# A change to a kernel

A Trainium2 kernel in raw Bass. Each change is traced through the code before it is run; then its result is given, and at the end why.

## The inputs

From the reference program:

~~~python
D_MODEL = 1024
BATCH = 1
SEQ = 256
DEPTH = 2
DEC_BATCH = 8
DEC_SEQ = 1
PAST_LEN = 1024
PAGE_SIZE = 128
N_POOL_LAYERS = (DEPTH + 1) // 2
N_NSA_LAYERS = DEPTH // 2
POOL_WINDOWS = (2, 4, 8, 16)
N_POOL_GROUPS = len(POOL_WINDOWS)
POOL_GROUP = D_MODEL // N_POOL_GROUPS
POOL_BUF = max(POOL_WINDOWS) - 1
N_HEADS = 16
HEAD_DIM = D_MODEL // N_HEADS
N_KV_HEADS = 4
GQA = N_HEADS // N_KV_HEADS
CMP_BLOCK = 32
SLC_BLOCK = 64
SLC_TOPK = 16
WINDOW = 512
Q_BLOCK = 64
N_BRANCH = 3
KV_W = N_KV_HEADS * HEAD_DIM
Q_W = N_HEADS * HEAD_DIM
NSA_IN_COLS = Q_W + 6 * KV_W + N_BRANCH * N_HEADS
FORCE_BONUS = 1000.0
D_FF = 3584
N_EXPERTS = 8
TOP_K = 2
EPS = 1e-6
NEG = -1e30
kernel_name = 'pool_nsa_hybrid_decode_step'
_drawn_inputs = setup_inputs
def setup_inputs(seed: int = 0) -> dict:
    key = jax.random.key(seed)
    k = jax.random.split(key, 24)
    f32 = jnp.float32
    n_pages = PAST_LEN // PAGE_SIZE
    n_used = DEC_BATCH * n_pages
    n_phys = n_used + n_used // 4
    win_buf = min(WINDOW, PAST_LEN)
    def nrm(kk, shape, s):
        return jax.random.normal(kk, shape, f32) * s
    page_table = jax.random.permutation(k[5], n_phys)[:n_used].astype(jnp.int32).reshape(DEC_BATCH, n_pages)
    return {
        'x_prompt': nrm(k[0], (BATCH, SEQ, D_MODEL), 1.0),
        'x_sample': nrm(k[1], (DEC_BATCH, DEC_SEQ, D_MODEL), 1.0),
        'state_pool': nrm(k[2], (N_POOL_LAYERS, DEC_BATCH, POOL_BUF, D_MODEL), 1.0),
        'cache_kv': nrm(k[3], (N_NSA_LAYERS, n_phys, PAGE_SIZE, 4, N_KV_HEADS, HEAD_DIM), 1.0),
        'state_win': nrm(k[4], (N_NSA_LAYERS, DEC_BATCH, win_buf, 2, N_KV_HEADS, HEAD_DIM), 1.0),
        'page_table': page_table,
        'norm_mix': 1.0 + nrm(k[6], (DEPTH, D_MODEL), 0.05),
        'w_pool': nrm(k[7], (N_POOL_LAYERS, N_POOL_GROUPS, POOL_GROUP, POOL_GROUP), POOL_GROUP ** -0.5),
        'pool_scale': 0.5 + nrm(k[8], (N_POOL_LAYERS, D_MODEL), 0.05),
        'w_nsa_in': nrm(k[9], (N_NSA_LAYERS, D_MODEL, NSA_IN_COLS), D_MODEL ** -0.5),
        'w_cmp_k': (1.0 + nrm(k[10], (N_NSA_LAYERS, CMP_BLOCK, N_KV_HEADS), 0.1)) / CMP_BLOCK,
        'w_cmp_v': (1.0 + nrm(k[11], (N_NSA_LAYERS, CMP_BLOCK, N_KV_HEADS), 0.1)) / CMP_BLOCK,
        'w_nsa_out': nrm(k[12], (N_NSA_LAYERS, Q_W, D_MODEL), Q_W ** -0.5),
        'norm_ffn': 1.0 + nrm(k[13], (DEPTH, D_MODEL), 0.05),
        'w_ffn_gate': nrm(k[14], (N_POOL_LAYERS, D_MODEL, D_FF), D_MODEL ** -0.5),
        'w_ffn_up': nrm(k[15], (N_POOL_LAYERS, D_MODEL, D_FF), D_MODEL ** -0.5),
        'w_ffn_down': nrm(k[16], (N_POOL_LAYERS, D_FF, D_MODEL), D_FF ** -0.5),
        'w_router': nrm(k[17], (N_NSA_LAYERS, D_MODEL, N_EXPERTS), D_MODEL ** -0.5),
        'w_moe_gate': nrm(k[18], (N_NSA_LAYERS, N_EXPERTS, D_MODEL, D_FF), D_MODEL ** -0.5),
        'w_moe_up': nrm(k[19], (N_NSA_LAYERS, N_EXPERTS, D_MODEL, D_FF), D_MODEL ** -0.5),
        'w_moe_down': nrm(k[20], (N_NSA_LAYERS, N_EXPERTS, D_FF, D_MODEL), D_FF ** -0.5),
        'norm_final': 1.0 + nrm(k[21], (D_MODEL,), 0.05),
    }
def setup_inputs(seed=0):
    import zlib
    import numpy as np
    out = dict(_drawn_inputs(seed))
    spreads = {}
    factors = {'w_cmp_k': 8.0, 'w_cmp_v': 6.163}
    for name, (base, spread) in spreads.items():
        noise = np.random.default_rng([zlib.crc32(name.encode()), seed]).standard_normal(out[name].shape)
        drawn = base * np.exp(spread * noise) if base else spread * noise
        out[name] = __import__('jax').numpy.asarray(drawn.astype(out[name].dtype))
    for name, factor in factors.items():
        out[name] = (out[name] * factor).astype(out[name].dtype)
    return out
~~~

## The kernel

This version passes the check below. Parts that the changes do not touch are left out, as marked.

~~~python
from contextlib import ExitStack
import numpy as np
import concourse.bass as bass
from concourse import mybir
F32 = mybir.dt.float32
I32 = mybir.dt.int32
U32 = mybir.dt.uint32
ALU = mybir.AluOpType
ACT = mybir.ActivationFunctionType
AX = mybir.AxisListType.X
P = 128
D = 1024
# ... lines 13 to 15 left out
T = TP + TS
EPS = 1e-6
NEG = -1e30
POOL_WINDOWS = (2, 4, 8, 16)
POOL_BUF = 15
NH, NKV, GQA, HD = 16, 4, 4, 64
KVW = NKV * HD
QW = NH * HD
PAST = 1024
PAGE = 128
NPAGE = PAST // PAGE
CMP = 32
NCMP_P = TP // CMP
NCMP_D = PAST // CMP
SLC = 64
NSLC_D = PAST // SLC
WIN = 512
FORCE = 1000.0
SCALE = HD ** -0.5
DFF = 3584
NE = 8
FG = 512
NG = DFF // FG
FS = FG // P
NSLOT = 7
TILE = NC * FG
TT = T // 3
CT = 32
NT = 3
# ... lines 45 to 51 stand in the diff
NTC = 3
MAXI = NE + 8
DENSE_TILES = 3 * NG
USES_BEFORE = 4
LOOP0 = NE - 1
GATE, UP, DOWN = range(3)
NK = 8
EXPERT_TILES = 3 * NK
PART_AT = (0, 2048)
PART_W = (512, 384)
PART_R = (4, 3)
HW = sum(PART_W)
SLOPES = np.exp2(-8.0 * np.arange(1, NH + 1, dtype=np.float32) / NH).astype(np.float32)
def constants():
    p = np.arange(P)
    f = np.float32
    out = {}
    out["ident"] = np.eye(P)
    out["ones"] = np.ones((P, P))
    t = np.arange(TP)[None, :]
    out["dist_p"] = np.where(t <= P + p[:, None], t - (P + p[:, None]), NEG)
    out["dist_d"] = np.broadcast_to(np.arange(PAST) - PAST, (P, PAST))
    mid = np.arange(NCMP_D) * CMP + (CMP - 1) / 2
    out["dist_c"] = np.broadcast_to(mid - PAST, (P, NCMP_D))
    out["slope"] = SLOPES[p % NH][:, None]
    i, n = np.arange(2)[None, :, None, None], np.arange(NCMP_P)[None, None, None, :]
# ... lines 78 to 94 left out
    out["before"] = p[:, None] < np.arange(TT)[None, :]
# ... lines 96 to 101 left out
    out["token"] = p[:, None] + TT * np.arange(NTC)[None, :]
# ... lines 103 to 111 left out
    before = np.zeros((P, TS))
# ... lines 113 to 140 left out
def build(nc, x_prompt, x_sample, state_pool, cache_kv, state_win, page_table, norm_mix, w_pool, pool_scale,
# ... lines 142 to 146 left out
    with ctx:
# ... lines 148 to 151 left out
        mm = nc.tensor.matmul
# ... lines 153 to 179 left out
        banks = ctx.enter_context(nc.psum_tensor("banks", [P, 8, 512], F32))
# ... lines 181 to 233 left out
        vcT = vcT_f.rearrange("p (b a n) -> p b a n", b=TS, a=2)
        kcT = kcT_f.rearrange("p (b a n) -> p b a n", b=TS, a=2)
        PR_f, PT_f = carve(ring[:, (Q_SLOT0 + 1) % NSLOT, :], 4 * 512, 4 * 512)
        odn = sc_w[:, 0:2 * KVW].rearrange("p (b n) -> p b n", b=2)
        PR = PR_f.rearrange("p (s r t) -> p s r t", s=4, r=2)
        PT = PT_f.rearrange("p (s t) -> p s t", s=4)
        pst = pst_f.rearrange("p (s n r) -> p s n r", s=4, n=4)
        NEG_MAX, SUM, INV_SUM, WEIGHT = range(4)
        vcn = [ring[:, b // 4, 3072 + KVW * (b % 4):3072 + KVW * (b % 4 + 1)] for b in range(TS)]
        PsT_f, PwT_f, PcT, PnT_f = carve(qz_f, 1024, 512, 128, 256)
        PsT = PsT_f.rearrange("p (c m) -> p c m", c=8)
        PwT = PwT_f.rearrange("p (c m) -> p c m", c=4)
        PnT = PnT_f.rearrange("p (r m) -> p r m", r=2)
        (_, xn_f, xe_f, msg_f, mh_f, ynat, Pm_f, Gm_f, GT, lg_f, l2_f, eq_f, oh1_f, oh2_f, sel_f, gate_f,
         posx_f, gx_f, one, ovr, items_f, xg) = carve(
            arena[:, :], NC * T, NTC * D, NC * CAP, NT * HW, NT * HW, D, NTC * CAP, NTC * CAP, T, 24, 24, 24,
            24, 24, 24, 24, NTC * NR * NE, NTC * NR * NE, 24, 328, 24, D)
        xn = xn_f.rearrange("p (j d) -> p j d", j=NTC)
        xe = xe_f.rearrange("p (c s) -> p c s", c=NC)
        msg = msg_f.rearrange("p (t n) -> p t n", t=NT)
        mh = mh_f.rearrange("p (t n) -> p t n", t=NT)
        Pm, Gm = (a.rearrange("p (j s) -> p j s", j=NTC) for a in (Pm_f, Gm_f))
        lg, l2, eq, oh1, oh2, sel, gate = (a.rearrange("p (j e) -> p j e", j=NTC)
                                           for a in (lg_f, l2_f, eq_f, oh1_f, oh2_f, sel_f, gate_f))
        posx, gx = (a.rearrange("p (j r e) -> p j r e", j=NTC, r=NR) for a in (posx_f, gx_f))
        posc, gxc = (a.rearrange("p (j c) -> p j c", j=NTC) for a in (posx_f, gx_f))
        yout = arena[:, 5952:5952 + NTC * D].rearrange("p (j d) -> p j d", j=NTC)
# ... lines 261 to 266 stand in the diff
        xw = arena[:, 5184:5184 + NC * T].rearrange("p (c t) -> p c t", c=NC)
        rs3 = sb("rs3", [P, NTC])
        items = sb("items", [1, MAXI + 1], I32)
        n_items = sb("n_items", [1, 1], I32)
        eps = sb("eps", [P, 1])
        consts_in, vecs_in, xin, xsin, states_in, wpool_in, band_in, small_in, wcmp_in = (
            sem(n) for n in ("consts_in", "vecs_in", "xin", "xsin", "states_in", "wpool_in", "band_in", "small_in",
                             "wcmp_in"))
        tile_in = [sem(f"tile_in{s}") for s in range(NK)]
        kp_in = {i: sem(f"kp_in{i}") for i in sorted(set(KPART_SLOT))}
        vb_in = {i: sem(f"vb_in{i}") for i in sorted(set(V_BUF))}
        stage_in = [sem(f"stage_in{i}") for i in range(3)]
        stored, rows_moved = sem("stored"), sem("rows_moved")
        g_in, rows_ready = sem("g_in"), sem("rows_ready")
        xt_ps, xt_act, xt_dve, tok_sums, tok_root, vec_ps, vec_sb, wkT_ps, wkT_sb, wb_ready = (
            sem(n) for n in ("xt_ps", "xt_act", "xt_dve", "tok_sums", "tok_root", "vec_ps", "vec_sb", "wkT_ps", "wkT_sb",
                             "wb_ready"))
        sq_ready, sq_added, ms_ready, rms_ready, h_ready = (sem(n) for n in (
            "sq_ready", "sq_added", "ms_ready", "rms_ready", "h_ready"))
        band_ready, pool_ps, pool_act, pool_dve, mixed, pool_added = (sem(n) for n in ("band_ready", "pool_ps", "pool_act", "pool_dve", "mixed", "pool_added"))
        gu_ps, silu_done, hid_done, down_ps, ffn_added = (sem(n) for n in (
            "gu_ps", "silu_done", "hid_done", "down_ps", "ffn_added"))
        proj_ps, gate_scaled, proj_dve, nat_ps, nat_act, nat_dve, gates_ps, gate_e, gates_ready = (sem(n) for n in (
            "proj_ps", "gate_scaled", "proj_dve", "nat_ps", "nat_act", "nat_dve", "gates_ps", "gate_e", "gates_ready"))
        qz_zero, qz_ready, cp_ready, vcp_ps, vcp_sb, rep_ps, vcz_ready, cs_ps, cs_in, cs_exp, cs_w, pcT_ps, pcT_sb = (
            sem(n) for n in ("qz_zero", "qz_ready", "cp_ready", "vcp_ps", "vcp_sb", "rep_ps", "vcz_ready", "cs_ps",
                             "cs_in", "cs_exp", "cs_w", "pcT_ps", "pcT_sb"))
# ... lines 294 to 303 left out
        P_ready, G_ready, xe_ps, xe_sb, tile_used, mgu_ps, msilu, mhid, mt_ps, mt_sb = (sem(n) for n in (
            "P_ready", "G_ready", "xe_ps", "xe_sb", "tile_used", "mgu_ps", "msilu", "mhid", "mt_ps", "mt_sb"))
        gt_ps, gt_sb, yn_sb, so_ps, so_added, yt_ps, y_ready, y_stored = (sem(n) for n in (
            "gt_ps", "gt_sb", "yn_sb", "so_ps", "so_added", "yt_ps", "y_ready",
# ... lines 308 to 330 left out
        def ffn_tile(wg, wu, wd, j):
            g, kind = divmod(j, 3)
# ... lines 333 to 337 left out
        def expert_view(kind, k):
            if kind != DOWN:
                return ring_f[:, 4 * HW * k:4 * HW * (k + 1)]
            part, q = divmod(k, 4)
# ... lines 342 to 344 left out
        def used(i, kind, k):
            return i * EXPERT_TILES + (kind * NK + k + 1)
        def tiles_before(i):
            if isinstance(i, int):
                return sum(ITEM_TILES[:i])
            return i * LT + (sum(ITEM_TILES[:LOOP0]) - LOOP0 * LT)
        def part_tiles_before(i):
            if isinstance(i, int):
                return 2 * sum(n - 1 for n in ITEM_TILES[:i])
            return i * (2 * (LT - 1)) + 2 * (sum(n - 1 for n in ITEM_TILES[:LOOP0]) - LOOP0 * (LT - 1))
        def moe_source(weights, kind, k):
# ... lines 356 to 358 left out
            part, q = divmod(k, 4)
# ... lines 360 to 369 left out
        def _(sp):
# ... lines 371 to 409 left out
            for t in range(DENSE_TILES + 5):
# ... lines 411 to 414 left out
                else:
                    g, kind = divmod(t - NSLOT, 3)
# ... lines 417 to 469 left out
            def expert_tile(i, kind, k, weights):
                if kind == UP:
                    sp.wait_ge(tile_used, used(i, GATE, k))
                elif kind == DOWN:
                    sp.wait_ge(tile_used, used(i, UP, min(k + 1, NK - 1)))
                elif not isinstance(i, int) or i > 0:
                    sp.wait_ge(tile_used, (i - 1) * EXPERT_TILES + (DOWN * NK + k + 1))
# ... lines 477 to 495 left out
            def chosen(i):
                return sp.value_load(items[0:1, i:i + 1] if isinstance(i, int) else items[0:1, bass.ds(i, 1)],
                                     min_val=0, max_val=NR * NE - 1)
            sp.wait_ge(table_ready, 1)
            for i in range(1, LOOP0):
                e = sp.snap(chosen(i) % NE, min_val=0, max_val=NE - 1)
                expert(i, [dyn(w, e) for w in (w_moe_gate, w_moe_up, w_moe_down)])
            count = sp.value_load(n_items[0:1, 0:1], min_val=NE, max_val=MAXI)
            with sp.Fori(LOOP0, count) as i:
# ... lines 505 to 507 left out
            for j in range(NTC):
                sp.wait_ge(y_ready, j + 1)
                n = min(TT, TP - j * TT)
                sp.dma_start(y_prompt[0, j * TT:j * TT + n], yout[0:n, j, :]).then_inc(y_stored, 16)
            sp.dma_start(y_sample.rearrange("b q d -> (b q) d"), yout[n:TT, NTC - 1, :]).then_inc(y_stored, 16)
            sp.wait_ge(y_stored, 16 * (NTC + 1))
            sp.wait_ge(stored, 16 * 10)
        @block.gpsimd
        def _(gp):
# ... lines 517 to 553 left out
            gp.wait_ge(xn_norm, NTC)
            gp.dma_start(h_rows.rearrange("(j p) d -> p j d", p=TT), xn[0:TT]).then_inc(stored, 16)
            def fetch_rows(i, nt):
                gp.wait_ge(rows_sb, i + 1)
                gp.wait_ge(xe_ps, i + 1)
                gp.indirect_dma_start(out=xg[0:CT * nt, :], out_offset=None, in_=h_rows,
                                      in_offset=bass.IndirectOffsetOnAxis(ap=rows_of[0:CT * nt, 0:1], axis=0)
                                      ).then_inc(xg_in, 16)
            gp.wait_ge(stored, 16 * 10)
            for i in range(LOOP0):
                fetch_rows(i, ITEM_TILES[i + 1])
            gp.wait_ge(xg_in, 16 * LOOP0)
            gp.dma_start(g_final[0:TT, :], bc(norm_final, 0, TT)).then_inc(xg_in, 16)
        @block.tensor
        def _(pe):
# ... lines 569 to 573 left out
            def keep_clock(n, bank):
                for _ in range(n):
                    mm(banks[:, bank, :], ones, cst[:, 0:512], start=True, stop=True)
# ... lines 577 to 590 left out
            for c in (1, 2, 3, 4, 5, 6, 7, 0):
# ... lines 592 to 597 left out
                mm(banks[:, c, 0:BAND0], x_nat[:, 0, c * P:(c + 1) * P], band[:, c // 2, 0:BAND0],
                   start=True, stop=False, skip_group_check=True)
            pe.wait_ge(band_ready, 3)
            pe.wait_ge(states_in, 16)
            def pool_chunk(c):
                mm(banks[:, c, P:TP], x_nat[:, 1, c * P:(c + 1) * P], band[:, c // 2, BAND0:BAND0 + P],
                   start=False, stop=False, skip_group_check=True)
                mm(banks[:, c, TP:T + TS], samp[:, c * P:(c + 1) * P], band[:, c // 2, BAND0 + P:],
                   start=False, stop=True, skip_group_check=True).then_inc(pool_ps, 1)
# ... lines 607 to 715 left out
            for w in range(9):
                j, quad = divmod(w, 3)
# ... lines 718 to 740 left out
            for r, kind in enumerate((KS_, KW_)):
                for a in range(2):
                    mm(banks[:, 3, TS * r:TS * (r + 1)], qa[:, a], zkv[:, 2 * kind + a, TP:T],
                       start=(r == 0 and a == 0), stop=(a == 1), skip_group_check=True)
# ... lines 745 to 754 left out
            def compressed_scores():
                pe.wait_ge(kc_act, 4)
                pe.wait_ge(kc_dve, 4)
                for j in range(2):
                    for a in range(2):
                        for i in range(4):
                            b, rows = 2 * i + j, slice(32 * i, 32 * (i + 1))
                            last = mm(banks[rows, 3, 32:32 + NCMP_D], qz[:, a, b, rows], kcT[:, b, a],
                                      start=False, stop=(j == 1 and a == 1), skip_group_check=True)
                last.then_inc(kc_used, 1)
            def key_round(r):
                p, a = divmod(r, 2)
# ... lines 767 to 774 left out
            def score_round(r):
                p, a = divmod(r, 2)
                j, piece = divmod(p, 3)
# ... lines 778 to 785 left out
                for i in range(4):
                    rows = slice(32 * i, 32 * (i + 1))
                    last = mm(banks[rows, piece, :], qz[:, a, 2 * i + j, rows], KT[:, r % 2, i], start=(j == 0 and a == 0),
                              stop=(j == 1 and a == 1), skip_group_check=True)
# ... lines 790 to 815 left out
            def where(pair):
                m, i = divmod(pair, 2)
                a, g = divmod(m, GQA)
# ... lines 819 to 842 left out
            def prompt_values(pair):
                m, a, g, i = where(pair)
                if i == 0:
                    if m >= 2:
                        pe.wait_ge(o_sb, m - 1)
                    mm(banks[:, m % 2, 0:TP], vcz[:, m], pcT, start=True, stop=False, skip_group_check=True)
                pe.wait_ge(pt_sb, 2 * pair + 2)
                for r, kind in enumerate((VS_, VW_)):
                    for t in range(i + 1):
                        for k2 in range(2):
# ... lines 853 to 855 left out
                            last = mm(banks[half, m % 2, i * P:(i + 1) * P], kvn[:, t, c0:c0 + HD],
                                      PT[:, (2 * pair + k2) % 4, at:at + P], start=False, stop=(r == 1 and t == i),
                                      skip_group_check=True)
# ... lines 859 to 889 left out
            for p in range(18):
                if p < 16:
                    prompt_scores(p)
                if p == 0:
                    keep_clock(7, 7)
# ... lines 895 to 919 left out
            def after_out(c):
# ... lines 921 to 923 left out
                for j in range(NTC):
                    last = mm(banks[0:TT, 7, NE * j:NE * (j + 1)], xw[:, c, j * TT:(j + 1) * TT], router[:, c, :],
                              start=(c == 0 and j == 0), stop=(c == NC - 1), skip_group_check=True)
# ... lines 927 to 935 left out
                for j in range(NTC):
                    last = tr(banks[0:TT, 1 + j, (c % 4) * P:(c % 4 + 1) * P], xw[:, c, j * TT:(j + 1) * TT], ident)
                if c % 4 == 3:
                    last.then_inc(xn_ps, 1)
            for c in range(NC):
                if c >= 3:
                    pe.wait_ge(wo_added, c - 2)
                for m in range(8):
                    a, g = divmod(m, GQA)
# ... lines 945 to 952 left out
            for j in range(NTC):
                last = tr(banks[0:TT, 0, j * P:(j + 1) * P], rms[:, j * TT:(j + 1) * TT], ident)
            last.then_inc(rt_ps, 1)
            keep_clock(2, 4)
            pe.wait_ge(sel_ready, 1)
            for j in range(NTC):
                for q in range(j + 1):
                    mm(banks[0:TT, 6, 32 + NE * j:32 + NE * (j + 1)],
                       K("before", TT) if q == j else ones[0:TT, 0:TT], sel[0:TT, q], start=(q == 0), stop=(q == j))
            for q in range(NTC):
                last = mm(banks[:, 6, 64:64 + NE], ones[0:TT, :], sel[0:TT, q], start=(q == 0), stop=(q == NTC - 1))
            last.then_inc(pos_ps, 1)
            def gather(nt):
                cap = CT * nt
                for c in range(NC):
                    for j in range(NTC):
                        last = mm(banks[:, 4 + c // 4, (c % 4) * cap:(c % 4 + 1) * cap],
                                  xn[0:TT, j, c * P:(c + 1) * P], Pm[0:TT, j, 0:cap], start=(j == 0), stop=(j == NTC - 1))
                last.then_inc(xe_ps, 1)
            def rows_of_next(i):
                pe.wait_ge(P_ready, i + 2)
                for j in range(NTC):
                    for t in range(LT):
                        for hf in range(2):
                            q = 2 * hf + t
                            last = mm(banks[CT * q:CT * (q + 1), 4, :], Pm[0:TT, j, CT * t:CT * (t + 1)],
                                      xn[0:TT, j, 512 * hf:512 * (hf + 1)], start=(j == 0), stop=(j == NTC - 1),
                                      skip_group_check=True)
                last.then_inc(xe_ps, 1)
            def turn_next(i):
                pe.wait_ge(rows_sb, i * 1 + 1)
                for b in range(4):
                    last = tr(banks[:, 5, P * b:P * (b + 1)], xg[:, P * b:P * (b + 1)], ident)
                last.then_inc(xe_ps, 1)
            def turn_rows(i, nt):
                cap = CT * nt
                pe.wait_ge(xg_in, i * 16 + 16)
                for c in range(NC):
                    last = tr(banks[:, 4 + c // 4, (c % 4) * cap:(c % 4 + 1) * cap],
                              xg[0:cap, c * P:(c + 1) * P], ident[0:cap, 0:cap])
                last.then_inc(xe_ps, 1)
            keep_clock(2, 4)
# ... lines 995 to 997 left out
            gather(ITEM_TILES[0])
            mm(banks[:, 7, :], ones, cst[:, 0:512], start=True, stop=True).then_inc(so_ps, NC)
            def products(kind, c, t, w):
                for part in range(2):
                    for q in range(4):
                        at = PART_AT[part] + PART_W[part] * q
                        last = mm(banks[CT * q:CT * (q + 1), 2 * t + part, 0:PART_W[part]], xe[:, c, CT * t:CT * (t + 1)],
                                  w[:, at:at + PART_W[part]], start=(c == 0), stop=(c == NC - 1), skip_group_check=True)
# ... lines 1006 to 1014 left out
            def gate_stage(i, first, nt, before):
# ... lines 1016 to 1018 left out
                for c in range(NC):
# ... lines 1020 to 1024 left out
                    last.then_inc(tile_used, 1)
                    if not first:
                        scatter(i - 1, before, c)
            def up_stage(i, first, nt, after):
                for c in range(NC):
# ... lines 1030 to 1038 left out
                    last.then_inc(tile_used, 1)
                    if c == 2:
# ... lines 1041 to 1043 left out
                        if isinstance(i, int):
                            pe.wait_ge(P_ready, i + 2)
                            for j in range(NTC):
                                last = mm(banks[0:CT * after, 6, 400:401], Pm[0:TT, j, 0:CT * after],
                                          K("token", TT)[:, j:j + 1], start=(j == 0), stop=(j == NTC - 1))
                        for j in range(NTC):
                            last = mm(banks[0:CT * nt, 7, j * TT:(j + 1) * TT], Gm[0:TT, j, 0:CT * nt], ident[0:TT, 0:TT],
                                      start=True, stop=True)
                        last.then_inc(gt_ps, 1)
                    if c == 3 and not isinstance(i, int):
                        rows_of_next(i)
            def down_products(k, nt, places):
                part, q4 = divmod(k, 4)
                w = expert_view(DOWN, k).rearrange("p (r n) -> p r n", n=D)
                for r in range(PART_R[part]):
                    for n in range(4 * places[0], 4 * places[1]):
                        place, q = divmod(n, 4)
                        t, h = (q % 2, 2 * (q // 2) + place) if place < 2 else (2, (q + 2) % 4)
                        at = PART_W[0] * part + P * r + CT * q4
                        last = mm(banks[CT * q:CT * (q + 1), 6 + place // 2, 256 * (place % 2):256 * (place % 2 + 1)],
                                  mh[:, t, at:at + CT], w[:, r, 256 * h:256 * (h + 1)],
                                  start=(k == 0 and r == 0 and place != 1), stop=(k == NK - 1 and r == PART_R[1] - 1),
                                  skip_group_check=True)
                return last
            def down_stage(i, nt, after):
                for t in range(nt):
                    if t or nt == 2:
# ... lines 1071 to 1077 stand in the diff
                    if k == 0 and nt == 3:
                        down_products(k, nt, (0, 2))
                        pe.wait_ge(mt_sb, tiles_before(i) + 3)
                        last = down_products(k, nt, (2, 3))
                    else:
                        last = down_products(k, nt, (0, nt))
                    last.then_inc(tile_used, 1)
                    if k == 3 and isinstance(i, int):
                        turn_rows(i, after)
                    if k == 3 and not isinstance(i, int):
                        turn_next(i)
                    if not isinstance(i, int) and k < 6:
                        if k == 5:
                            pe.wait_ge(xe_sb, i * 2 + 4)
# ... lines 1092 to 1099 stand in the diff
                    at = c * P + CT * q
                    last = mm(banks[CT * q:CT * (q + 1), 6 + c % 2, 0:T], ynat[0:CT * nt, at:at + CT], GT[0:CT * nt, :],
                              start=True, stop=True, skip_group_check=True)
                last.then_inc(so_ps, 1)
            def rows_of_x(w):
                j, hf = divmod(w, 2)
                for c in range(4):
                    mm(banks[0:TT, w, c * P:(c + 1) * P], xT[:, 4 * hf + c, j * TT:(j + 1) * TT], ident,
                       start=(c == 0), stop=(c == 3), skip_group_check=True)
            def item(i, first, nt, before, after):
                gate_stage(i, first, nt, before)
                up_stage(i, first, nt, after)
                down_stage(i, nt, after)
            for i in range(LOOP0):
                item(i, i == 0, ITEM_TILES[i], ITEM_TILES[i - 1], ITEM_TILES[i + 1])
            pe.wait_ge(table_ready, 1)
# ... lines 1116 to 1128 stand in the diff
            def squares(added, base, which):
                for c in which:
                    act.wait_ge(added, base + (c + 1))
                    fn(sq[:, c], xT[:, c], ACT.Square).then_inc(sq_ready, 1)
            def root(k, bank):
                act.wait_ge(ms_ready, k + 1)
                fn(rms[:, :], banks[:, bank, 0:T], ACT.Sqrt, bias=eps[:, 0:1], scale=1.0 / D).then_inc(rms_ready, 1)
            act.wait_ge(filled, 1)
            fn(tok_rms[:, 0:1], eps[:, 0:1], ACT.Sqrt)
            act.wait_ge(xin, 16)
            for j in range(3):
                R = slice(0, P if j < 2 else TS)
                if j == 2:
                    act.wait_ge(xsin, 16)
                if j:
                    act.wait_ge(tok_sums, j)
                fn(sq_out[R, :], x_nat[:, j, :] if j < 2 else samp[R, :], ACT.Square, accum_out=tok_ss[R, j:j + 1]
                   ).then_inc(tok_sums, 1)
                act.wait_ge(tok_sums, j + 1)
                fn(tok_rms[R, j:j + 1], tok_ss[R, j:j + 1], ACT.Sqrt, bias=eps[R, 0:1], scale=1.0 / D).then_inc(tok_root, 1)
            for c in range(5, NC):
                act.wait_ge(xt_ps, c + 1)
                nc.scalar.copy(xT[:, c], banks[:, c, 0:T]).then_inc(xt_act, 1)
            act.wait_ge(vec_sb, 1)
            for c in range(1, NC, 2):
                act.wait_ge(pool_ps, c + 1)
                fn(pl[:, c], banks[:, c, 0:T], ACT.Copy, scale=vecT[:, V_MIX0, c:c + 1]).then_inc(pool_act, 1)
# ... lines 1156 to 1159 left out
            for u in range(FS * NG):
# ... lines 1161 to 1163 left out
                fn(sg[:, u % 2], gate_x[:, :], ACT.Silu).then_inc(silu_done, 1)
            squares(ffn_added, NC * (NG - 1), range(NC))
            root(1, 7)
            for w in range(0, 9, 2):
                act.wait_ge(nat_ps, w + 1)
                j, quad = divmod(w, 3)
# ... lines 1170 to 1172 left out
            fn(gn[:, 0:2], banks[:, 5, 0:96].rearrange("p (j n) -> p j n", j=2), ACT.Exp, scale=-1.0)
            fn(gn[0:TS, 2], banks[0:TS, 5, 96:144], ACT.Exp, scale=-1.0).then_inc(gate_e, 1)
            act.wait_ge(xc_ps, 1)
            for dst, x in ((kcT, 0), (vcT, 1)):
                for hf in range(2):
                    v = banks[HD * hf:HD * (hf + 1), 0, :].rearrange("p (b n s a k) -> p b a n s k", b=4, n=16, s=2, a=2)
                    for k2 in range(2):
                        nc.scalar.copy(dst[HD * k2:HD * (k2 + 1), 0:4, :, 16 * hf:16 * (hf + 1)], v[:, :, :, :, x, k2]
                                       ).then_inc(kc_act, 1)
            for r in range(ROUNDS):
# ... lines 1183 to 1187 left out
                if r == 4:
                    act.wait_ge(cs_in, 1)
                    fn(pcp_f, pcp_f, ACT.Exp).then_inc(cs_exp, 1)
# ... lines 1191 to 1193 left out
            fn(sc_c, sc_c, ACT.Exp, bias=sm[:, 0:1], accum_out=sm[:, 3:4]).then_inc(dec_exp, 1)
# ... lines 1195 to 1199 left out
            fn(sc_s, sc_s, ACT.Exp, bias=sm[:, 1:2], accum_out=sm[:, 4:5])
            fn(sc_w, sc_w, ACT.Exp, bias=sm[:, 2:3], accum_out=sm[:, 5:6]).then_inc(dec_exp, 1)
# ... lines 1202 to 1207 left out
            for p in range(18):
                if p < 16:
                    width = P * (p % 2 + 1)
                    for n in (2 * p, 2 * p + 1):
                        act.wait_ge(ps_max, n + 1)
                        for r in range(2):
                            last = fn(PR[:, n % 4, r, 0:width], PR[:, n % 4, r, 0:width], ACT.Exp,
# ... lines 1215 to 1230 left out
            def rows_out(hf, j):
                nc.scalar.copy(xn[0:TT, j, 512 * hf:512 * (hf + 1)], banks[0:TT, 1 + j, :]).then_inc(xn_act, 1)
            for c in range(NC):
                act.wait_ge(wo_added, c + 1)
                fn(sq[:, c], xT[:, c], ACT.Square).then_inc(sq_ready, 1)
                if c == 5:
                    act.wait_ge(xn_ps, 1)
                    for j in range(NTC):
                        rows_out(0, j)
            act.wait_ge(ms_ready, 3)
            fn(rms[:, :], banks[:, 0, 0:T], ACT.Sqrt, bias=eps[:, 0:1], scale=1.0 / D).then_inc(rms_ready, 1)
            act.wait_ge(xn_ps, 2)
            for j in range(2):
                rows_out(1, j)
            act.wait_ge(top_gap, 1)
            fn(one[0:TT, 6:9], one[0:TT, 6:9], ACT.Exp).then_inc(top_exp, 1)
            def xe_copies(nt):
                cap = CT * nt
                for hf in range(2):
                    nc.scalar.copy(xe[:, 4 * hf:4 * hf + 4, 0:cap],
                                   banks[:, 4 + hf, 0:4 * cap].rearrange("p (c s) -> p c s", c=4)).then_inc(xe_sb, 1)
            act.wait_ge(xe_ps, 1)
            xe_copies(ITEM_TILES[0])
            def item(i, nt, after):
                for t in range(nt):
                    if t < nt - 1:
                        act.wait_ge(mgu_ps, part_tiles_before(i) + (t + 1))
                    else:
                        act.wait_ge(tile_used, used(i, GATE, NK - 1))
                    for part in range(2):
# ... lines 1261 to 1266 stand in the diff
                    nc.scalar.copy(rows_of[0:CT * after, :], banks[0:CT * after, 6, 400:401]).then_inc(rows_sb, 1)
                else:
                    act.wait_ge(xe_ps, i * 2 + (LOOP0 + 2 - 2 * LOOP0))
                    nc.scalar.copy(xg[:, 0:512], banks[:, 4, :]).then_inc(rows_sb, 1)
                for t in range(nt):
                    act.wait_ge(mt_ps, tiles_before(i) + (t + 1))
                    for part in range(2):
                        a = PART_W[0] * part
                        last = nc.scalar.copy(mh[:, t, a:a + PART_W[part]], banks[:, 2 * t + part, 0:PART_W[part]])
                    last.then_inc(mt_sb, 1)
                if isinstance(i, int):
                    act.wait_ge(xe_ps, i + 2)
                    xe_copies(after)
                else:
                    act.wait_ge(xe_ps, i * 2 + (LOOP0 + 3 - 2 * LOOP0))
                    turned = banks[:, 5, :].rearrange("p (c h s) -> p c h s", c=4, h=2)
                    for hf in range(2):
                        nc.scalar.copy(xe[:, 4 * hf:4 * hf + 4, 0:CT * LT], turned[:, :, hf]).then_inc(xe_sb, 1)
# ... lines 1285 to 1290 stand in the diff
                        last = nc.scalar.copy(ynat[64:96, 256 * h:256 * (h + 1)], banks[CT * q:CT * (q + 1), 7, 0:256])
                last.then_inc(yn_sb, 1)
            for i in range(LOOP0):
                item(i, ITEM_TILES[i], ITEM_TILES[i + 1])
            act.wait_ge(table_ready, 1)
# ... lines 1296 to 1302 stand in the diff
                   ).then_inc(sq_ready, 1)
                act.wait_ge(sq_ready, 3 * NC + j + 1)
                fn(y_rms[0:TT, j:j + 1], y_ss[0:TT, j:j + 1], ACT.Sqrt, bias=eps[0:TT, 0:1], scale=1.0 / D
                   ).then_inc(rms_ready, 1)
        @block.vector
        def _(dve):
            V = nc.vector
            tt, ts, stt, red = V.tensor_tensor, V.tensor_scalar, V.scalar_tensor_tensor, V.tensor_reduce
            step = Steps(dve, dve_steps)
            def inverse_root(k):
                dve.wait_ge(rms_ready, k + 1)
                step(V.reciprocal(rstd[:, :], rms[:, :]))
                step.settle()
            V.memset(eps[:, :], EPS).then_inc(filled, 1)
            V.memset(warm, 0.0).then_inc(filled, 1)
            step(V.memset(tok_rstd, 1.0))
            step.settle()
            def x_chunks(cs):
                for c in cs:
                    dve.wait_ge(xt_ps, c + 1)
                    V.tensor_copy(xT[:, c], banks[:, c, 0:T]).then_inc(xt_dve, 1)
            def scale_band(j, c0, c1):
                R = slice(0, P if j < 2 else TS)
                dve.wait_ge(tok_root, j + 1)
                step(V.reciprocal(tok_rstd[R, j:j + 1], tok_rms[R, j:j + 1]))
                step.settle()
# ... lines 1329 to 1450 left out
            for w in range(1, 9, 2):
                dve.wait_ge(nat_ps, w + 1)
                j, quad = divmod(w, 3)
# ... lines 1454 to 1507 left out
            def compressed_columns():
                dve.wait_ge(xc_ps, 2)
                for dst, x in ((kcT, 0), (vcT, 1)):
                    for hf in range(2):
                        v = banks[HD * hf:HD * (hf + 1), 1, :].rearrange("p (b n s a k) -> p b a n s k", b=4, n=16, s=2, a=2)
                        for k2 in range(2):
                            V.tensor_copy(dst[HD * k2:HD * (k2 + 1), 4:8, :, 16 * hf:16 * (hf + 1)], v[:, :, :, :, x, k2]
# ... lines 1515 to 1527 left out
            def head(n):
                m, r = divmod(n, 4)
                a, g = divmod(m, GQA)
                i, k2 = divmod(r, 2)
# ... lines 1532 to 1546 left out
            for hf in range(2):
                step(stt(sc_s[:, 512 * hf:512 * (hf + 1)], K("dist_d")[:, 512 * hf:512 * (hf + 1)], slope,
                         banks[:, hf, :], ALU.mult, ALU.add))
# ... lines 1550 to 1639 left out
            R = slice(0, TT)
# ... lines 1641 to 1643 left out
            step(V.tensor_copy(lg[R], banks[R, 7, 0:NTC * NE].rearrange("p (j e) -> p j e", j=NTC)))
            step.settle()
            order3 = bc(K("e_order", TT), 1, NTC)
# ... lines 1647 to 1666 left out
            step(V.reciprocal(rs3[R, :], banks[R, 0, 0:NTC * P].rearrange("p (j x) -> p j x", j=NTC)[:, :, 0]))
# ... lines 1668 to 1670 left out
            V.tensor_copy(xn[0:TT, 2, 512:1024], banks[0:TT, 3, :]).then_inc(xn_dve, 1)
# ... lines 1672 to 1682 left out
            step(stt(l2[R], banks[R, 6, 32:32 + NTC * NE].rearrange("p (j e) -> p j e", j=NTC), 1.0, sel[R], ALU.add,
                     ALU.mult))
            step.settle()
            step(ts(posx[R, :, 0], l2[R], -1.0, None, ALU.add))
            step.settle()
            def places(code, nt):
                cap = CT * nt
                for j in range(NTC):
                    last = ts(Pm[R, j, 0:cap], K("iota_s", TT)[:, 0:cap], posc[R, j, bass.ds(code, 1)], None, ALU.is_equal)
                last.then_inc(P_ready, 1)
            for j in range(NTC):
                last = ts(Pm[R, j, 0:CT * ITEM_TILES[0]], K("iota_s", TT)[:, 0:CT * ITEM_TILES[0]], posc[R, j, 0:1], rs3[R, j:j + 1],
                          ALU.is_equal, ALU.mult)
            last.then_inc(P_ready, 1)
            for r in range(NR):
                step(tt(gx[R, :, r], oh1[R], oh2[R], ALU.add))
                if r:
                    step(ts(posx[R, :, r], l2[R], -1.0 - OFFSETS[r], None, ALU.add))
            cnt, key, rank, turn8 = (ovr[0:1, 8 * n:8 * n + 8] for n in range(4))
            same = ovr[0:1, 32:96].rearrange("o (i e) -> o i e", i=NE)
            picks, over, flags, codes = (ovr[0:1, 96 + 56 * n:152 + 56 * n] for n in range(4))
            rows5 = picks.rearrange("o (r e) -> o r e", r=NR - 1)
            step(V.tensor_copy(cnt, banks[0:1, 6, 64:64 + NE]))
            step(V.memset(items_f[0:1, :], 0.0))
            step.settle()
            step(stt(key, cnt, float(NE), K("key_add", 1), ALU.mult, ALU.add))
            step(tt(over.rearrange("o (r e) -> o r e", r=NR - 1), bc(cnt, 1, NR - 1),
                    K("over_min", 1).rearrange("o (r e) -> o r e", r=NR - 1), ALU.is_gt))
# ... lines 1711 to 1720 stand in the diff
            step(tt(same, bc(turn8, 2, NE), bc(key, 1, NE), ALU.is_equal))
            step(tt(flags, over, picks, ALU.mult))
            step.settle()
            step(tt(same, same, bc(K("e_index", 1), 1, NE), ALU.mult))
            step(tt(codes, flags, K("over_code", 1), ALU.mult))
            step(red(ovr[0:1, 320:321], flags, AX, ALU.add))
            step.settle()
            step(red(items_f[0:1, 0:NE], same, AX, ALU.add))
            step(V.max(items_f[0:1, NE:2 * NE], codes))
            step(ts(ovr[0:1, 321:322], ovr[0:1, 320:321], float(NE), None, ALU.add))
            step.settle()
            V.tensor_copy(items[0:1, :], items_f[0:1, 0:MAXI + 1]).then_inc(so_added, NC)
            dve.wait_ge(so_added, NC)
            V.tensor_copy(n_items[0:1, :], ovr[0:1, 321:322]).then_inc(table_ready, 1)
            dve.wait_ge(table_ready, 1)
            step.settle()
            def code_of(i):
                return dve.value_load(items[0:1, i:i + 1] if isinstance(i, int) else items[0:1, bass.ds(i, 1)],
                                      min_val=0, max_val=NR * NE - 1)
            def weighted_places(code, nt):
                cap = CT * nt
                for j in range(NTC):
                    last = ts(Gm[R, j, 0:cap], K("iota_s", TT)[:, 0:cap], posc[R, j, bass.ds(code, 1)],
                              gxc[R, j, bass.ds(code, 1)], ALU.is_equal, ALU.mult)
                last.then_inc(G_ready, 1)
            dve.wait_ge(xe_ps, 1)
            for j in range(NTC):
                ts(xn[R, j], xn[R, j], rs3[R, j:j + 1], None, ALU.mult).then_inc(xn_norm, 1)
            def scattered(i):
                for c in range(NC):
                    dve.wait_ge(so_ps, i * NC + (NC + c + 1))
                    tt(xT[:, c], banks[:, 6 + c % 2, 0:T], xT[:, c], ALU.add).then_inc(so_added, 1)
            def item(i, first, nt, after):
                if not first:
                    scattered(i - 1)
                weighted_places(code_of(i), nt)
                places(code_of(i + 1), after)
# ... lines 1758 to 1763 stand in the diff
                    if t < nt - 1:
                        dve.wait_ge(mgu_ps, part_tiles_before(i) + (nt + t))
                    else:
                        dve.wait_ge(tile_used, used(i, UP, NK - 1))
                    for part in range(2):
                        a = PART_W[0] * part
# ... lines 1770 to 1775 stand in the diff
            with dve.Fori(LOOP0, count) as i:
                item(i, False, LT, LT)
            dve.wait_ge(xg_in, 16 * (LOOP0 + 1))
            for j in range(NTC):
                dve.wait_ge(rms_ready, 4 + j)
                step(V.reciprocal(y_rstd[R, j:j + 1], y_rms[R, j:j + 1]))
                step.settle()
                stt(yout[R, j].rearrange("p (h d) -> p h d", h=2), banks[R, Y_PAIRS[j]:Y_PAIRS[j] + 2, :],
                    y_rstd[R, j:j + 1], g_final[R, :].rearrange("p (h d) -> p h d", h=2), ALU.mult, ALU.mult).then_inc(y_ready, 1)
INPUTS = ["x_prompt", "x_sample", "state_pool", "cache_kv", "state_win", "page_table", "norm_mix", "w_pool",
          "pool_scale", "w_nsa_in", "w_cmp_k", "w_cmp_v", "w_nsa_out", "norm_ffn", "w_ffn_gate", "w_ffn_up",
          "w_ffn_down", "w_router", "w_moe_gate", "w_moe_up", "w_moe_down", "norm_final"]
OUTPUTS = [(1, TP, D), (TS, 1, D), (1, 1, POOL_BUF, D), (1, TS, POOL_BUF, D), (1, 1, TP, 4, NKV, HD),
           (1, TS, 1, 4, NKV, HD), (1, 1, TP, 2, NKV, HD), (1, TS, WIN, 2, NKV, HD)]
def kernel(**inputs):
    import concourse.bacc as bacc
    from concourse.bass_utils import run_bass_kernel_spmd as run
    nc = bacc.Bacc("TRN2", target_bir_lowering=False, num_devices=1)
    arrays, args = {}, []
    for name in INPUTS:
        a = np.ascontiguousarray(inputs[name])
        arrays["in_" + name] = a
        args.append(nc.dram_tensor("in_" + name, a.shape, mybir.dt.from_np(a.dtype), kind="ExternalInput").ap())
    table = np.concatenate(list(constants().values()), axis=1)
    arrays["in_consts"] = table
    args.append(nc.dram_tensor("in_consts", table.shape, F32, kind="ExternalInput").ap())
# ... lines 1802 to 1806 left out
~~~

## The check

Each version is built for the chip and then run in the instruction-level simulator with its race detector on. The run must end, and the outputs must be finite and agree with the reference within bounds. A version can fail by a data race, a semaphore race, a deadlock, NaN or inf, wrong values, a read of memory that it has not written, or a refusal by the build. The simulator fills memory that was never written with NaN and refuses most reads of bytes that still belong to an earlier tile.

## Change 1, to the kernel above

~~~diff
--- before.py
+++ after.py
@@ -45,7 +45,7 @@
 BAND0 = P + POOL_BUF + 1
 BAND = BAND0 + P + 2 * TS
 CAP = NT * CT
-ITEM_TILES = (3, 2, 3, 3, 2, 3, 3, 2)
+ITEM_TILES = (3, 3, 2, 3, 3, 2, 3, 2)
 LT = ITEM_TILES[-1]
 OFFSETS = (0, 64, 128, 192, 256, 96, 160, 224)
 NR = len(OFFSETS)
@@ -261,6 +261,7 @@
         Y_PAIRS = (0, 2, 4)
         y_sq = arena[:, 0:D].rearrange("p (h d) -> p h d", h=2)
         y_rms, y_ss, y_rstd = (arena[:, D + 4 * n:D + 4 * n + NTC] for n in range(3))
+        GT2 = xg[:, 512:512 + T]
         g_final = arena[:, NC * T - D:NC * T]
         rows_of = sb("rows_of", [P, 1], U32)
         h_rows = nc.dram_tensor("h_rows", (T, D), F32).ap()
@@ -1071,7 +1072,7 @@
                         turn_hidden(i, t)
                 if isinstance(i, int):
                     pe.wait_ge(rows_sb, i + 1)
-                pe.wait_ge(gt_sb, i + 1)
+                pe.wait_ge(gt_sb, i + 1 if isinstance(i, int) else i * 2 + (1 - LOOP0))
                 pe.wait_ge(mt_sb, tiles_before(i) + 2)
                 for k in range(NK):
                     wait_expert_tile(pe, i, DOWN, k)
@@ -1092,8 +1093,8 @@
                         rows_of_x(k)
             def scatter(i, nt, c):
                 if c == 0:
-                    pe.wait_ge(gt_sb, i + 1)
-                    pe.wait_ge(yn_sb, i + 1)
+                    pe.wait_ge(gt_sb, i + 1 if isinstance(i, int) else i * 2 + (2 - LOOP0))
+                    pe.wait_ge(yn_sb, i + 1 if isinstance(i, int) else i * 2 + (2 - LOOP0))
                 if c >= 2:
                     pe.wait_ge(so_added, i * NC + (NC + c - 1))
                 for q in range(4):
@@ -1116,13 +1117,14 @@
             count = pe.value_load(n_items[0:1, 0:1], min_val=NE, max_val=MAXI)
             with pe.Fori(LOOP0, count) as i:
                 item(i, False, LT, NT, LT)
-            pe.wait_ge(gt_sb, count)
-            pe.wait_ge(yn_sb, count)
-            for w in range(6):
-                j, hf = divmod(w, 2)
-                mm(banks[0:TT, w, :], GT[0:CT * LT, j * TT:(j + 1) * TT],
-                   ynat[0:CT * LT, 512 * hf:512 * (hf + 1)], start=False, stop=True, skip_group_check=True
-                   ).then_inc(yt_ps, 1)
+                keep_clock(1, 7)
+                pe.wait_ge(gt_sb, i * 2 + (2 - LOOP0))
+                pe.wait_ge(yn_sb, i * 2 + (1 - LOOP0))
+            for j in range(NTC):
+                mm(banks[0:TT, 2 * j, :], GT[0:64, j * TT:(j + 1) * TT], ynat[0:64, 0:512],
+                   start=False, stop=True, skip_group_check=True).then_inc(yt_ps, 1)
+                mm(banks[0:TT, 2 * j + 1, :], GT2[64:P, j * TT:(j + 1) * TT], ynat[64:P, 512:1024],
+                   start=False, stop=True, skip_group_check=True).then_inc(yt_ps, 1)
         @block.scalar
         def _(act):
             fn = nc.scalar.activation
@@ -1261,6 +1263,8 @@
                         a = PART_W[0] * part
                         last = fn(msg[:, t, a:a + PART_W[part]], banks[:, 2 * t + part, 0:PART_W[part]], ACT.Silu)
                     last.then_inc(msilu, 1)
+                if not isinstance(i, int):
+                    fn(y_rms[0:TT, 0:1], eps[0:TT, 0:1], ACT.Sqrt)
                 if isinstance(i, int):
                     act.wait_ge(gt_ps, i + 1)
                     act.wait_ge(xg_in, i * 16)
@@ -1285,6 +1289,8 @@
                 act.wait_ge(tile_used, i * EXPERT_TILES + EXPERT_TILES)
                 for hf in range(2):
                     last = nc.scalar.copy(ynat[0:64, 512 * hf:512 * (hf + 1)], banks[64 * hf:64 * (hf + 1), 6, :])
+                    if hf == 0 and not isinstance(i, int):
+                        last.then_inc(yn_sb, 1)
                 if nt == 3:
                     for h in range(4):
                         q = (h + 2) % 4
@@ -1296,7 +1302,6 @@
             count = act.value_load(n_items[0:1, 0:1], min_val=NE, max_val=MAXI)
             with act.Fori(LOOP0, count) as i:
                 item(i, LT, LT)
-            fn(y_rms[0:TT, 0:1], eps[0:TT, 0:1], ACT.Sqrt)
             for j in range(NTC):
                 act.wait_ge(yt_ps, 2 * j + 2)
                 fn(y_sq[0:TT], banks[0:TT, Y_PAIRS[j]:Y_PAIRS[j] + 2, :], ACT.Square, accum_out=y_ss[0:TT, j:j + 1]
@@ -1711,10 +1716,11 @@
             step.settle()
             step(V.max(rank, key))
             step.settle()
-            step(V.tensor_copy(turn8[:, 0:1], rank[:, 0:1]))
-            step(V.tensor_copy(turn8[:, 2:8].rearrange("o (x t) -> o x t", t=3)[:, :, 0:2],
-                               rank[:, 1:5].rearrange("o (x t) -> o x t", t=2)))
-            step(V.tensor_copy(turn8[:, 1::3], rank[:, 5:8]))
+            step(V.tensor_copy(turn8[:, 0:6].rearrange("o (x t) -> o x t", t=3)[:, :, 0:2],
+                               rank[:, 0:4].rearrange("o (x t) -> o x t", t=2)))
+            step(V.tensor_copy(turn8[:, 6:7], rank[:, 4:5]))
+            step(V.tensor_copy(turn8[:, 2:6:3], rank[:, 5:7]))
+            step(V.tensor_copy(turn8[:, 7:8], rank[:, 7:8]))
             step(ts(rows5[:, 0:4], bc(key, 1, 4), rank[:, 5:6], None, ALU.is_le))
             step(ts(rows5[:, 4:7], bc(key, 1, 3), rank[:, 5:6], None, ALU.is_gt))
             step.settle()
@@ -1758,6 +1764,7 @@
                 dve.wait_ge(gt_ps, i + 1)
                 if not isinstance(i, int):
                     V.memset(GT[CT * LT:CAP, :], 0.0)
+                    V.tensor_copy(GT2[64:P, :], banks[0:64, 7, 0:T])
                 V.tensor_copy(GT[0:CT * nt, :], banks[0:CT * nt, 7, 0:T]).then_inc(gt_sb, 1)
                 for t in range(nt):
                     dve.wait_ge(msilu, tiles_before(i) + (t + 1))
@@ -1770,6 +1777,9 @@
                         last = tt(msg[:, t, a:a + PART_W[part]], msg[:, t, a:a + PART_W[part]],
                                   banks[:, 2 * t + part, 0:PART_W[part]], ALU.mult)
                     last.then_inc(mhid, 1)
+                if not isinstance(i, int):
+                    dve.wait_ge(tile_used, i * EXPERT_TILES + EXPERT_TILES)
+                    V.tensor_copy(ynat[64:P, 512:1024], banks[64:P, 6, :]).then_inc(gt_sb, 1)
             for i in range(LOOP0):
                 item(i, i == 0, ITEM_TILES[i], ITEM_TILES[i + 1] if i + 1 < LOOP0 else LT)
             count = dve.value_load(n_items[0:1, 0:1], min_val=NE, max_val=MAXI)
~~~

### Trace

1. Hunks in order.
 - `ITEM_TILES` goes to (3,3,2,3,3,2,3,2).
 - `GT2 = xg[:, 512:512 + T]` is a new alias in the arena.
 - The `down_stage` wait on `gt_sb` becomes 2i-6 inside the loop (LOOP0 = 7).
 - The `scatter` waits on `gt_sb` and `yn_sb` become 2i-5 for non-int i.
 - The PE loop gains `keep_clock(1, 7)` (bank 7) and two waits. The final products use `GT` rows 0:64 and `GT2` rows 64:128 into banks 0 to 5.
 - The ACT `y_rms` warm-up Sqrt moves into the loop.
 - ACT adds a `yn_sb` increment after the first `ynat` half.
 - `turn8` is filled in another order.
 - DVE adds a copy of bank 7 into `GT2`.
 - DVE adds a copy of bank 6, partitions 64:128, into `ynat[64:P, 512:1024]`, with a second `gt_sb` increment.

2. Tile counts. The first seven sum to 3+3+2+3+3+2+3 = 19; the old sum was 3+2+3+3+2+3+3 = 19. `LT` stays 2. `tiles_before(7)` by the loop formula is 14 + (19-14) = 19, equal to the static sum. `part_tiles_before(7)` is 14 + 2(12-7) = 24, and the static form gives 2·12 = 24. Item 6 still has 3 tiles, so `before=NT` in loop trip 7 is right. Item 1 now fetches 96 rows: `rows_of[0:CT * after]` with after=3 writes the 96 indices that `fetch_rows(0, 3)` reads, and `turn_rows(0, 3)` reads `xg[0:96]`. The counts agree.

3. `turn8`. The view `[:, 0:6]` with t=3, columns 0:2, names positions 0,1,3,4 and takes ranks 0 to 3. Position 6 takes rank 4, `2:6:3` names 2 and 5 with ranks 5 and 6, and position 7 takes rank 7. All eight are written, and three-tile positions 0,1,3,4,6 hold ranks 0 to 4. The thresholds at `rank[:, 5:6]` still split five from three. `step.settle()` stands before `same` reads `turn8`.

4. `gt_sb`. Static items 0 to 6 leave 7. In loop trip 7 the GT copy makes 8 and the `ynat` copy 9; trip 8 makes 10 and 11. `down_stage(7)` waits for 14-6 = 8. The added PE wait asks for 14-5 = 9. `scatter(6)` from trip 7 takes the non-int branch and waits for 12-5 = 7; `scatter(7)` waits for 9. For a last trip of 15 the values are 24 and 25. Only DVE increments it, and each wait names one increment.

5. `yn_sb`. Static leaves 7. Trip 7 gives 8 after half 0 and 9 after half 1, since `last.then_inc(yn_sb, 1)` then sits on half 1 (nt is 2). The PE wait after the item is 14-6 = 8: half 0 only. Does the final product then read an unfinished half? It reads `ynat[0:64, 0:512]`, which half 0 wrote, and `ynat[64:P, 512:1024]`, which DVE wrote before `gt_sb` 9. Half 1's destination, `ynat[0:64, 512:1024]`, is not read there. The next scatter asks for 9, so it covers both halves.

6. Removed waits after the loop: `gt_sb, count` and `yn_sb, count`. The in-loop waits replace them, and `min_val=NE` gives at least one trip (7 to 7).

7. Deadlock? DVE now waits at the item's end for `tile_used` (i+1)·24. Before that PE needs `P_ready` i+2, `gt_sb` 2i-6 and `mhid`, all of which DVE issues earlier in the same item. `mt_sb`, `rows_sb` and `xe_sb` come from ACT, which does not wait on DVE's new copy. PE then waits for that copy before the next trip. No cycle appears.

8. `GT2` memory. T is 264, so columns 512:776 of 1024. ACT's loop write and PE's transposes use `xg[:, 0:512]`, which is disjoint. The last DMA into rows 64:96 is the fetch for item 6 (3 tiles), consumed by `turn_rows(5, 3)`; DVE writes `GT2` only after `gt_ps` 8, later on PE. The copy moves input partitions 0:64 to output 64:128, both quadrant starts. The final read is behind `gt_sb`.

9. Stale rows. In trips 8 and up, scatter uses three tiles with `GT[64:96]` set to zero. `ynat[64:96]` columns 0:512 hold item 6's finite values, and columns 512:1024 now hold the finite bank 6 copy. Zero times finite adds nothing. The `ynat[64:P]` write waits for all of item i's PE work, so scatter i-1 has already read it.

10. Final products. Operands `GT2[64:P]` and `ynat[64:P]` both start at partition 64, a row-tile start. Each j writes banks 2j and 2j+1, so the two row tiles use different banks. Banks were opened by `rows_of_x` with `start=(c == 0)`, whose four pieces cover 512 columns, so start=False adds. ACT's `yt_ps` wait of 2j+2 still matches two increments per j.

11. `keep_clock(1, 7)`. Bank 7's last reader in the trip is DVE's GT copy, complete at `gt_sb` 2i-6. With nt = 2, `down_products` places 0 and 1 use only bank 6, and ACT's bank 7 reads belong to nt = 3. Scatter c=1 starts bank 7 afresh. Closed.

12. `y_rms` sits at arena column 1024, below `g_final` at 1088:2112, and shares no column with `xn` (from 2112). Its later real values come behind ACT's `yt_ps` wait, which PE raises only after its wait for the last trip's `yn_sb`, and DVE waits for `rms_ready`. What earlier phases kept there is left out, but they precede the MoE loop.

13. Bank 6 reads. ACT half 1 reads `banks[64:128, 6, :]`, and the new DVE copy reads `banks[64:P, 6, :]`. Both wait only for `tile_used` (i+1)·24. Does anything order them? No printed line does. The Trainium skill's PSUM page states that ScalarE and VectorE reads on one bank and quadrant at once raise a collision on the device. No byte is written by either, so the values conflict nowhere. Whether the check counts two reads is not shown. This remains a real hardware hazard and the main doubt. Both reads end before the next write to bank 6: scatter c=0 waits for 9 on both semaphores.

14. Weighing. Semaphore values, ranks, aliases and zero-padding all trace correctly. The riskiest access is the DVE read of bank 6 beside ACT's. The `scatter` waits close it against writes, but nothing closes it as a simultaneous read. A data-race detector looks for a write in the pair, so the version is expected to pass, with a PSUM bank conflict as the likeliest failure.

Verdict before the run: it passes the check (chance of passing: 64 in 100).

### Result

The version failed with a data race.

~~~text
PsumBankConflict: PSUM bank conflict (core 0): Activation READ(banks) and the earlier DVE READ(banks) both use PSUM bank 6, partitions 64-95, and nothing orders them: the earlier instruction is DVE instruction #779 and engine Activation is only synchronized with DVE instructions through #778.
Prior Instruction I-15598 : DVE TensorCopy wait:S[tile_used]>=R[DVE_tmp_15595] out=[dt.float32@arena_set+1023040:[[15800, 64], [1, 512]]] in=[dt.float32@banks_set+265216:[[4096, 64], [1, 512]]]  update:S[gt_sb]++1
Current Instruction I-13340 : ACT TensorCopy out=[dt.float32@arena_set+11840:[[15800, 64], [1, 512]]] in=[dt.float32@banks_set+265216:[[4096, 64], [1, 512]]]  update:S[yn_sb]++1
~~~

## Trying a fix

Step 13 found this. DVE #779 is the loop's `ynat[64:P, 512:1024]` copy; ACT's read at banks offset 265216 is half 1, partition 64, bank 6. ACT needs a wait on that copy's `gt_sb` increment, 2i-5, before half 1; half 0 lies in other quadrants and stays free.

~~~diff
--- before.py
+++ after.py
@@ -1289,4 +1289,6 @@
                 act.wait_ge(tile_used, i * EXPERT_TILES + EXPERT_TILES)
                 for hf in range(2):
+                    if hf == 1 and not isinstance(i, int):
+                        act.wait_ge(gt_sb, i * 2 + (2 - LOOP0))
                     last = nc.scalar.copy(ynat[0:64, 512 * hf:512 * (hf + 1)], banks[64 * hf:64 * (hf + 1), 6, :])
                     if hf == 0 and not isinstance(i, int):
~~~

Trip 7 raises `gt_sb` to 8 at the GT copy and 9 at the bank 6 copy, so ACT's threshold 14-5 = 9 covers #779. DVE's copy needs `tile_used` and earlier ACT work only, never half 1, so no cycle forms. Uncounted later increments follow on the same DVE queue. `yn_sb` counts are unchanged, and the PE wait still needs only half 0. The remaining risk is a second fault in the new final products or left-out lines. Chance of passing: 86 in 100.

The patched version passed the check.

The run confirms that no conflict or other fault remains under the check; the patched version was not run on a chip. The patch cures the fault: in each loop trip ACT's half 1 starts only after DVE's bank 6 read is complete. It gives up the overlap of those two reads and nothing else of the change, and half 0 stays free beside DVE's copy. No other printed place needs the same mend.

## Why change 1 failed

The deciding rule comes from the Trainium skill's PSUM page and is enforced by the check: two engines may not access one bank and quadrant at once, two reads included. Before the change DVE did not read bank 6 at that point, so ACT's wait for `tile_used` was enough.

A chip would be harmed where the reads overlap: the page measures `PSUM_COLLISION`, status 1004 and mostly wrong data for ScalarE-read with VectorE-read. This kernel on a chip: not run.

The trace in hindsight. Step 13 found the pair and that "No printed line does" order it, then step 14 dismissed it: "A data-race detector looks for a write in the pair". That was assumed without support, and the check does count two reads. Step 13's inference "No byte is written by either, so the values conflict nowhere" is false for a chip: the rule goes by bank and quadrant, and colliding reads can return wrong data.

The missing order is certain from the code: the two waits for `tile_used` are identical, and the ranges `64:P` and `64:128` are the same partitions. That holds on every loop trip, so 64 in 100 for a pass was too high. Step 7 even records that ACT "does not wait on DVE's new copy", using it only to exclude a deadlock. The other counts hold on recount: 19 tiles, `gt_sb` 8 and 9 in trip 7, 24 and 25 in trip 15. The pass of the patched version is consistent with them.

To carry over. When a change adds an access to a PSUM bank, look for every access by another engine to the same bank and 32-partition quadrant that could run at the same time, and require an order between the two even if both only read. Two accesses released by the same semaphore value are one such case.
